# A change to a kernel

A Trainium2 kernel in raw Bass. Each change is traced through the code before it is run; then its result is given, and at the end why.

## The inputs

From the reference program:

~~~python
D_MODEL = 1024
BATCH = 1
SEQ = 256
DEPTH = 1
HEAD_DIM = 128
H_DELTA = D_MODEL // HEAD_DIM
DK_DELTA = HEAD_DIM
DV_DELTA = HEAD_DIM
CONV_WIDTH = 4
CHUNK = 64
H_DIFF = D_MODEL // HEAD_DIM
DH_DIFF = HEAD_DIM // 2
DV_DIFF = HEAD_DIM
Q_BLOCK = 128
N_BUCKETS = 32
MAX_DISTANCE = 128
N_EXPERTS = 32
TOP_K = 4
D_FF = D_MODEL
SWIGLU_LIMIT = 7.0
SWIGLU_ALPHA = 1.702
EXPERT_BLOCK = 256
EPS = 1e-6
W_DELTA_QK = H_DELTA * DK_DELTA
W_DELTA_V = H_DELTA * DV_DELTA
W_DIFF_QK = H_DIFF * 2 * DH_DIFF
W_DIFF_V = H_DIFF * DV_DIFF
CONV_CH = 2 * W_DELTA_QK + W_DELTA_V
IN_SPLITS = (W_DELTA_QK, W_DELTA_QK, W_DELTA_V, W_DELTA_V, H_DELTA, H_DELTA,
             W_DIFF_QK, W_DIFF_QK, W_DIFF_V, D_MODEL, D_MODEL)
D_IN = sum(IN_SPLITS)
kernel_name = 'hybrid_gdn_diffattn_moe_block'
_drawn_inputs = setup_inputs
def setup_inputs(seed: int = 0) -> dict:
    key = jax.random.key(seed)
    ks = jax.random.split(key, 24)
    def nrm(k, shape, scale):
        return scale * jax.random.normal(k, shape, jnp.float32)
    dt = jnp.exp(jax.random.uniform(ks[5], (DEPTH, H_DELTA), jnp.float32, math.log(1e-3), math.log(1e-1)))
    return {
        'x': nrm(ks[0], (BATCH, SEQ, D_MODEL), 1.0),
        'g_mix': 1.0 + nrm(ks[1], (DEPTH, D_MODEL), 0.02),
        'w_in': nrm(ks[2], (DEPTH, D_MODEL, D_IN), D_MODEL ** -0.5),
        'b_gate': nrm(ks[3], (DEPTH, 2, D_MODEL), 0.1),
        'conv_w': nrm(ks[4], (DEPTH, CONV_WIDTH, CONV_CH), CONV_WIDTH ** -0.5),
        'a_log': jnp.log(jax.random.uniform(ks[6], (DEPTH, H_DELTA), jnp.float32, 1.0, 16.0)),
        'dt_bias': dt + jnp.log(-jnp.expm1(-dt)),
        'g_delta_out': 1.0 + nrm(ks[7], (DEPTH, DV_DELTA), 0.02),
        'q_norm': 1.0 + nrm(ks[8], (DEPTH, DH_DIFF), 0.02),
        'k_norm': 1.0 + nrm(ks[9], (DEPTH, DH_DIFF), 0.02),
        'lambda_q1': nrm(ks[10], (DEPTH, DH_DIFF), 0.1),
        'lambda_k1': nrm(ks[11], (DEPTH, DH_DIFF), 0.1),
        'lambda_q2': nrm(ks[12], (DEPTH, DH_DIFF), 0.1),
        'lambda_k2': nrm(ks[13], (DEPTH, DH_DIFF), 0.1),
        'g_subln': 1.0 + nrm(ks[14], (DEPTH, DV_DIFF), 0.02),
        'rel_bias': nrm(ks[15], (N_BUCKETS, H_DIFF), 0.5),
        'w_o': nrm(ks[16], (DEPTH, D_MODEL, D_MODEL), D_MODEL ** -0.5),
        'g_ffn': 1.0 + nrm(ks[17], (DEPTH, D_MODEL), 0.02),
        'w_router': nrm(ks[18], (DEPTH, D_MODEL, N_EXPERTS), D_MODEL ** -0.5),
        'b_router': nrm(ks[19], (DEPTH, N_EXPERTS), 0.01),
        'w_up': nrm(ks[20], (DEPTH, N_EXPERTS, D_MODEL, 2 * D_FF), D_MODEL ** -0.5),
        'b_up': nrm(ks[21], (DEPTH, N_EXPERTS, 2 * D_FF), 0.02),
        'w_down': nrm(ks[22], (DEPTH, N_EXPERTS, D_FF, D_MODEL), D_FF ** -0.5),
        'b_down': nrm(ks[23], (DEPTH, N_EXPERTS, D_MODEL), 0.02),
    }
def setup_inputs(seed=0):
    import zlib
    import numpy as np
    out = dict(_drawn_inputs(seed))
    spreads = {}
    factors = {'lambda_q1': 5.385, 'b_up': 5.65, 'b_down': 6.483, 'g_delta_out': 3.145}
    for name, (base, spread) in spreads.items():
        noise = np.random.default_rng([zlib.crc32(name.encode()), seed]).standard_normal(out[name].shape)
        drawn = base * np.exp(spread * noise) if base else spread * noise
        out[name] = __import__('jax').numpy.asarray(drawn.astype(out[name].dtype))
    for name, factor in factors.items():
        out[name] = (out[name] * factor).astype(out[name].dtype)
    return out
~~~

## The kernel

This version passes the check below. Parts that the changes do not touch are left out, as marked.

~~~python
import math
from contextlib import ExitStack
import concourse.bass as bass
import numpy as np
from concourse import mybir
F32 = mybir.dt.float32
BF16 = mybir.dt.bfloat16
I32 = mybir.dt.int32
U32 = mybir.dt.uint32
ALU = mybir.AluOpType
ACT = mybir.ActivationFunctionType
AX_X = mybir.AxisListType.X
P = 128
EPS = 1e-6
LAM_INIT = 0.8 - 0.6 * math.exp(-0.3 * 0)
LIMIT = 7.0
ALPHA = 1.702
MAX_DISTANCE = 128
TOP_K = 4
SLOTS = 64
FUTURE = -1e30
def bucket_ranges(n_buckets, seq):
    exact = n_buckets // 2
    n = np.arange(seq)
    nf = np.maximum(n, 1).astype(np.float32)
    far = exact + (np.log(nf / exact) / math.log(MAX_DISTANCE / exact) * (n_buckets - exact)).astype(np.int32)
    b = np.where(n < exact, n, np.minimum(far, n_buckets - 1))
    return [(int(n[b == i].min()), int(n[b == i].max())) for i in range(n_buckets)]
def block_kernel(nc, x, g_mix, w_in, b_gate, conv_w, a_log, dt_bias, g_delta_out, q_norm, k_norm,
                 lambda_q1, lambda_k1, lambda_q2, lambda_k2, g_subln, rel_bias, w_o, g_ffn,
                 w_router, b_router, w_up, b_up, w_down, b_down, out):
    _, T, D = x.shape
    NB = T // P
    KC = D // P
    H = D // P
    E = w_router.shape[2]
    F = w_down.shape[2]
    NBUCK = rel_bias.shape[0]
    assert NB == 2 and KC == 8 and F == D and E == 32
    C_Q, C_K, C_V, C_Z, C_BA = 0, D, 2 * D, 3 * D, 4 * D
    C_QD = 4 * D + 2 * H
    C_KD, C_VD, C_GA, C_GB = C_QD + D, C_QD + 2 * D, C_QD + 3 * D, C_QD + 4 * D
    GROUPS = [C_K, C_Q, C_V, C_QD, C_KD, C_VD, C_Z, C_GA, C_GB]
    NPIECE = 2 * len(GROUPS)
    QD, KD, VD, Z, GA, GB = range(6)
    def w_place(n):
        return 7 + n % 3
    RING = [0, 1, 2, 3, 4, 5, 6, 9, 7, 8]
    NSLOT = len(RING)
    EARLY = {14: (0,), 15: (1,), 16: (2,), 17: (3, 4, 5)}
    NEARLY = 6
    SLABS = 6 * E
    per_slot = [(SLABS - i + NSLOT - 1) // NSLOT for i in range(NSLOT)]
    items_b = []
    for g in (QD, KD, VD, Z, GA):
        items_b += [(g, b, n) for n in range(2) for b in range(NB)]
    items_b += [(GB, b, n) for b in range(NB) for n in range(2)]
    no_b = {it: i for i, it in enumerate(items_b)}
    after = {}
    def put(i, *its):
        after.setdefault(i, []).extend(its)
    put(0, ("kt",))
# ... lines 63 to 86 left out
        put(22 + 2 * h, ("aw", h))
        put(23 + 2 * h, ("a2", h))
        put(24 + 2 * h, ("a3", h))
    for i in after:
        after[i].sort(key=lambda it: {"aw": 0, "a2": 0, "a1": 2}.get(it[0], 1))
    put(39, ("odn",))
    put(40, ("oan",))
    sched = []
    extra = {2: [("ba",)], 4: [("gc",)], 5: [("gr",)], 8: [("E",)], 12: [("nr", 0)], 19: [("kq", 0, 0)], 20: [("kq", 0, 1)],
             21: [("kq", 1, 0)], 22: [("kq", 1, 1)]}
    for t in range(24):
        sched.append(("tile", t))
        if 3 <= t < 19:
# ... lines 100 to 104 left out
    USES_A = {"kq", "kt", "vt", "n2", "y1", "y2", "y3", "yt", "s1", "o0", "ks", "qs", "o1"}
    nA = {it: i for i, it in enumerate([it for it in sched if it[0] in USES_A])}
    nB = {it: i for i, it in enumerate([it for it in sched if it[0] in ("qt", "ktd")])}
    ROOTS = ["x", "k", "qd", "kd", "oa", "od", "r0", "r1"]
    ctx = ExitStack()
    with ctx:
        ctx.enter_context(nc.allow_non_contiguous_dma(reason="small parameter vectors"))
        def sb(name, shape, dt=F32):
            return ctx.enter_context(nc.sbuf_tensor(name, shape, dt))
        def sem(name):
            return ctx.enter_context(nc.semaphore(name))
        ring = sb("ring", [P, NSLOT, 4 * D])
        xt = sb("xt", [P, NB, D])
        hT = sb("hT", [P, KC, T])
        buf_a = sb("buf_a", [P, 2 * D])
        buf_b = sb("buf_b", [P, 2 * D])
        buf_c = sb("buf_c", [P, 2 * D])
        consts = sb("consts", [P, 5, P])
        ident, tri, negm, gdor, gsubr = (consts[:, i, :] for i in range(5))
        bup3 = sb("bup3", [99, 2 * D], BF16)
        wrt = sb("wrt", [P, KC, E])
        brow = sb("brow", [P, E])
        tri_b = sb("tri_b", [P, P], BF16)
        ones_b = sb("ones_b", [P, P], BF16)
        iota_s = sb("iota_s", [P, P])
        iota_e = sb("iota_e", [P, E])
# ... lines 131 to 137 left out
        def heads_of(ap):
            return ap.rearrange("p (b h j) -> p b h j", b=NB, h=H)
        kqT = ring[:, 0, :].rearrange("p (h b s j) -> p h b s j", h=H, b=NB, s=2)
        Vp = heads_of(ring[:, 1, 0:2 * D])
        EP = heads_of(ring[:, 1, 2 * D:])
# ... lines 143 to 155 left out
        raw = ring[:, 5, 0:768].rearrange("p (i t) -> p i t", i=3)
        acc = ring[:, 5, 768:1536].rearrange("p (i t) -> p i t", i=3)
        sg = ring[:, 5, 1536:2304].rearrange("p (i t) -> p i t", i=3)
        sqb = ring[:, 5, 2304:3328].rearrange("p (i t) -> p i t", i=4)
        atq = ring[:, 5, 0:2 * D].rearrange("p (h t) -> p h t", h=H)
        atk = ring[:, 5, 2 * D:].rearrange("p (h t) -> p h t", h=H)
        bup_f = ring[0:97, 6, 0:2 * D]
        bup_t = ring[0:97, 6, 2 * D:3 * D].bitcast(BF16)
        M32 = ring[0:64, 6, 0:D].rearrange("p (c r) -> p c r", c=32)
        Tc = ring[0:64, 6, D:2 * D].rearrange("p (r s) -> p r s", r=32)
        Tc_f = ring[0:64, 6, D:2 * D]
        tmp32 = ring[0:64, 6, 2 * D:3 * D]
        lgt = [ring[:, 6, 768 * i:768 * (i + 1)].rearrange("p (m k) -> p m k", m=2) for i in range(2)]
        aw = [ring[:, 6, 1536 + 384 * i:1536 + 384 * (i + 1)] for i in range(2)]
        aT = [ring[:, 6, 2304 + 384 * i:2304 + 384 * (i + 1)].rearrange("p (k q) -> p k q", k=3) for i in range(2)]
        tmpg = [ring[:, 6, 3 * D + 512 * i:3 * D + 512 * (i + 1)] for i in range(2)]
        junk = ring[:, 3, 2 * D:3 * D]
        xn = buf_a[:, :].rearrange("p (b d) -> p b d", b=NB)
        qdt = xn
        OD = xn
        kdt = buf_b[:, :].rearrange("p (b d) -> p b d", b=NB)
        OA = kdt
        OA_h = heads_of(buf_b[:, :])
        OD_h = heads_of(buf_a[:, :])
        gz = buf_c[:, :].rearrange("p (b d) -> p b d", b=NB)
# ... lines 181 to 183 left out
        pb = ctx.enter_context(nc.psum_tensor("pb", [P, 8, 512], F32))
# ... lines 185 to 189 left out
        r_dram = nc.dram_tensor("t5_rows", [8, P, 384], F32)
        m_dram = nc.dram_tensor("m_blocks", [64, 1024], F32)
        t_dram = nc.dram_tensor("t_blocks", [64, 1024], F32)
        at = [0]
        def small(n=16):
            at[0] += n
            return sm[:, at[0] - n:at[0]]
        def small_bh():
            return small(16).rearrange("p (b h) -> p b h", b=2)
# ... lines 199 to 217 left out
        GT = moe2[:, 1536:1792]
# ... lines 219 to 240 left out
        s_ident, s_const = sem("identity_built"), sem("constants_built")
        s_bupld, s_bup, s_bgst = sem("b_up_loaded"), sem("b_up_split"), sem("gate_bias_terms_placed")
# ... lines 243 to 245 left out
        s_pj, s_pjf = sem("projections_done"), sem("projections_taken")
# ... lines 247 to 258 left out
        s_kds = sem("kd_scaled")
        s_lam = sem("lambda_ready")
        s_lg, s_nm, s_ex = sem("logits_done"), sem("row_max_ready"), sem("exp_done")
        s_aw, s_atr, s_aT = sem("attn_weights_ready"), sem("attn_transposed"), sem("attnT_ready")
        s_od, s_ode = sem("attn_output_done"), sem("attn_output_taken")
        s_oap, s_oar = sem("oa_squared"), sem("oa_reduced")
        s_gs, s_gm, s_gd = sem("gate_tanh_done"), sem("gate_product_done"), sem("gain_product_done")
        s_mix, s_mtr, s_mixT = sem("mix_ready"), sem("mix_transposed"), sem("mixT_ready")
        s_wo, s_x1 = sem("w_o_product_done"), sem("x1_ready")
        s_lr, s_top, s_tex, s_cho = sem("router_logits_done"), sem("top_values_ready"), sem("top_exp_done"), sem("choice_ready")
        s_cs, s_plan, s_gtt = sem("positions_summed"), sem("route_plan_ready"), sem("gates_transposed")
        s_ml, s_bdn, s_wrt = sem("moe_params_loaded"), sem("b_down_loaded"), sem("router_scaled")
        s_xtr1, s_x1T, s_xTl, s_zero, s_gpad = sem("x1_transposed"), sem("x1T_ready"), sem("last_x1T_ready"), sem("moe_tiles_zeroed"), sem("padded_gates_ready")
# ... lines 272 to 283 left out
        def w_piece(n):
            if n < NPIECE:
                c = GROUPS[n // 2] + 512 * (n % 2)
                return win[:, c:c + 512].rearrange("(k p) n -> p k n", p=P)
            return w_o[0][:, 512 * (n - NPIECE):512 * (n - NPIECE) + 512].rearrange("(k p) n -> p k n", p=P)
        def piece_at(n):
            return ring[:, w_place(n), :].rearrange("p (k n) -> p k n", n=512)
        def piece_count(n):
            return 16 * (n // 3 + 1)
        def slot(s):
            return ring[:, RING[s % NSLOT], :]
        def slab_count(r, s):
            return r * (16 * per_slot[s % NSLOT]) + 16 * (s // NSLOT + 1)
        @block.sync
        def _(sp):
            def slab(s):
                e, j = s // 6, s % 6
                if j < 4:
                    return w_up[0, e][j * 2 * P:(j + 1) * 2 * P, :].rearrange("(p c) n -> p (c n)", c=2)
                return w_down[0, e][(j - 4) * 4 * P:(j - 3) * 4 * P, :].rearrange("(p c) n -> p (c n)", c=4)
            def consumed(r, s):
                e, j = s // 6, s % 6
                if j == 3:
                    sp.wait_ge(s_up, r * E + e + 1)
                elif j == 5:
                    sp.wait_ge(s_dn, r * E + e + 1)
                else:
                    sp.wait_ge(s_sused, r * (4 * E) + 4 * e + (1, 2, 3, 0, 4)[j])
            def load(s):
                sp.dma_start(slot(s), slab(s)).then_inc(s_slab[s % NSLOT], 16)
            def front_dead(i):
                if RING[i] <= 2:
                    sp.wait_ge(s_psAf, nA[("o1",)] + 1)
                elif RING[i] in (4, 5):
                    sp.wait_ge(s_ode, H)
                elif RING[i] == 6:
                    sp.wait_ge(s_gm, 24 - 4 * 3)
                elif RING[i] == 3:
                    sp.wait_ge(s_oar, 1)
                    sp.wait_ge(s_ode, H)
                elif RING[i] >= 7:
                    sp.wait_ge(s_used, {9: 18, 7: 19, 8: 20}[RING[i]])
            for b in range(NB):
                sp.dma_start(xt[:, b, :], x[0, b * P:(b + 1) * P, :]).then_inc(s_x[b], 16)
            for n in range(NPIECE + 2):
                if n >= 3:
                    sp.wait_ge(s_used, n - 2)
                if n == 8:
# ... lines 332 to 336 left out
                    sp.wait_ge(s_mst, 16 * 8)
                    sp.wait_ge(s_bup, 1)
                    sp.dma_start(ring[0:64, 6, 0:D], m_dram.ap()).then_inc(s_m32, 16)
                sp.dma_start(piece_at(n), w_piece(n)).then_inc(s_piece[n % 3], 16)
                for s in EARLY.get(n, ()):
                    front_dead(s)
# ... lines 343 to 373 left out
        def _(pool):
            n = [0]
            def link(ins):
                n[0] += 1
                ins.then_inc(s_pool, 1)
                pool.wait_ge(s_pool, n[0])
            link(pool.memset(ident, 0.0))
            pool.affine_select(out=ident, in_=ident, compare_op=ALU.not_equal, fill=1.0, base=0, pattern=[[-1, P]], channel_multiplier=1).then_inc(s_ident, 1)
            for i in range(3):
                pool.dma_start(bup_f[32 * i:32 * i + 32, :], b_up[0]).then_inc(s_bupld, 16)
            pool.dma_start(bup_f[96:97, :], b_gate.rearrange("a g d -> a (g d)")).then_inc(s_bupld, 16)
            pool.dma_start(gdor, g_delta_out[0:1, :].to_broadcast([P, P])).then_inc(s_rows, 16)
            pool.dma_start(gsubr, g_subln[0:1, :].to_broadcast([P, P])).then_inc(s_rows, 16)
            pool.wait_ge(s_ident, 1)
            pool.memset(tri, 1.0)
            pool.memset(negm, 0.0)
            pool.memset(ones[:, :], 1.0)
# ... lines 391 to 402 left out
            pool.wait_ge(s_rbld, 16)
            pool.memset(rowbuf[:, T:384], FUTURE)
            for i, (lo, hi) in enumerate(bucket_ranges(NBUCK, T)):
                ins = pool.tensor_copy(rowbuf[:, T - 1 - hi:T - lo], rowbuf[:, 384 + i:385 + i].to_broadcast([8, hi - lo + 1]))
            link(ins)
            pool.dma_start(r_dram.ap(), rowbuf[:, None, 0:384].to_broadcast([8, P, 384])).then_inc(s_t5st, 16)
            pool.wait_ge(s_bupld, 16 * 4)
            for i in range(3):
                link(pool.tensor_copy(bup_t, bup_f))
                pool.dma_start(bup3[96 + i:97 + i, :], bup_t[96:97, :]).then_inc(s_bgst, 16)
                link(pool.tensor_copy(bup3[32 * i:32 * i + 32, :], bup_t[32 * i:32 * i + 32, :]))
                if i < 2:
                    pool.wait_ge(s_bgst, 16 * (i + 1))
                    link(pool.tensor_tensor(bup_f, bup_f, bup_t, ALU.subtract))
            pool.wait_ge(s_bgst, 16 * 3)
            pool.wait_ge(s_rows, 32)
            link(pool.tensor_scalar(gsubr, gsubr, 0.5 * (1.0 - LAM_INIT), None, ALU.mult))
            pool.sem_inc(s_bup, 1)
            for b in range(NB):
                ins = pool.memset(T0[:, b], 0.0)
            link(ins)
            pool.sem_inc(s_t0z, 1)
            pool.dma_start(gffn_pairs.rearrange("p (j c) -> p j c", c=2), g_ffn[0].rearrange("(j p c) -> p j c", p=P, c=2)).then_inc(s_ml, 16)
            pool.dma_start(wrt[:, :, :], w_router[0].rearrange("(c p) e -> p c e", p=P)).then_inc(s_ml, 16)
            pool.dma_start(brow[:, :], b_router[0:1, :].to_broadcast([P, E])).then_inc(s_ml, 16)
            pool.wait_ge(s_t5st, 16)
            pool.wait_ge(s_lam, 1)
# ... lines 430 to 440 left out
            for i, src in enumerate((qdt, kdt)):
                if i:
                    pool.wait_ge(s_red, 1)
                for j in range(4):
                    pool.wait_ge(s_pjf, 24 + 4 * i + j + 1)
                    _, b, n_ = items_b[4 * i + j]
                    pool.tensor_tensor(sq_c[:, b, 512 * n_:512 * n_ + 512], src[:, b, 512 * n_:512 * n_ + 512], src[:, b, 512 * n_:512 * n_ + 512], ALU.mult).then_inc(s_sqp, 1)
            for b in range(NB):
                pool.wait_ge(s_psAf, nA[(("o0",), ("o1",))[b]] + 1)
                pool.tensor_tensor(Mt[:, b], OA_h[:, b], OA_h[:, b], ALU.mult).then_inc(s_oap, 1)
            pool.wait_ge(s_gm, 4)
            for b in range(NB):
                pool.tensor_tensor(gz_h[:, b], gz_h[:, b], gdor[:, None, :].to_broadcast([P, H, P]), ALU.mult).then_inc(s_gd, 1)
            pool.wait_ge(s_mtr, 4)
            link(pool.memset(ys, 0.0))
            pool.memset(selg, 0.0).then_inc(s_zero, 1)
            for n_ in range(2):
                pool.dma_start(ys[64 * n_:64 * n_ + E, :], b_down[0][:, 512 * n_:512 * n_ + 512]).then_inc(s_bdn, 16)
        @block.scalar
        def _(act_e):
            sc = nc.scalar
            n = [0]
            def link(ins):
                n[0] += 1
                ins.then_inc(s_act, 1)
                act_e.wait_ge(s_act, n[0])
            act_e.dma_start(par_rows[0:96, :], conv_w[0].rearrange("w (t p) -> (w t) p", p=P)).then_inc(s_par, 16)
            for at_, src in ((0, g_mix), (8, g_ffn)):
                act_e.dma_start(rows2[at_:at_ + 8, :], src[0:1].rearrange("a (t p) -> (a t) p", p=P)).then_inc(s_par, 16)
            for i, src in enumerate((q_norm, k_norm)):
                for m in range(2):
                    act_e.dma_start(rows2[16 + i:17 + i, 64 * m:64 * m + 64], src[0:1, :]).then_inc(s_par, 16)
            for b in range(NB):
                act_e.wait_ge(s_x[b], 16)
                sc.activation(xn[:, b, :], xt[:, b, :], ACT.Square, accum_out=ss[:, b:b + 1]).then_inc(s_ss, 1)
            def root(name, y, w):
                act_e.wait_ge(s_var, ROOTS.index(name) + 1)
                sc.activation(y, w, ACT.Sqrt).then_inc(s_root, 1)
# ... lines 479 to 485 left out
            def tok2(ap):
                return ap.rearrange("p (b j) -> p b j", b=2)
            def silu_out(t):
                return vT[:, t - 16, :].rearrange("p (b j) -> p b j", b=2) if t >= 16 else kqT[:, t % 8, :, t // 8, :]
            def conv_tanh(t):
                act_e.wait_ge(s_conv, t + 1)
                if t >= 3:
                    act_e.wait_ge(s_silu, t - 2)
                sc.activation(sg[:, t % 3, :], acc[:, t % 3, :], ACT.Tanh).then_inc(s_sig, 1)
            def square(t):
                act_e.wait_ge(s_silu, t + 1)
                if t >= 4:
                    act_e.wait_ge(s_nmm, t - 3)
                sc.activation(tok2(sqb[:, t % 4, :]), silu_out(t), ACT.Square).then_inc(s_sq, 1)
            def takeA(it, dst, src=psA):
                act_e.wait_ge(s_psA, nA[it] + 1)
                sc.copy(dst, src).then_inc(s_psAf, 1)
            def take_turned_weights(h):
                act_e.wait_ge(s_atr, h + 1)
                if h >= 2:
                    act_e.wait_ge(s_od, h - 1)
                sc.copy(aT[h % 2], pb[:, 6, 0:3 * P].rearrange("p (k q) -> p k q", k=3)).then_inc(s_aT, 1)
            for it in sched:
# ... lines 509 to 561 left out
                    sc.copy(atq[:, :, b * P:(b + 1) * P], psB).then_inc(s_psBf, 1)
                elif it[0] == "pj" and it[2] == 1:
                    q = it[1]
                    g, b, n_ = items_b[q]
                    src = pb[:, q % 2, :]
                    cols = slice(512 * n_, 512 * n_ + 512)
                    act_e.wait_ge(s_pj, 24 + q + 1)
                    turned = [t for t in after.get(2 * q + 1, []) if t[0] == "a2"]
                    for t in turned:
                        take_turned_weights(t[1])
                    if g in (QD, KD):
                        sc.copy((qdt, kdt)[g][:, b, cols], src).then_inc(s_pjf, 1)
                    elif g == VD:
                        act_e.wait_ge(s_psAf, nA[("vt", 1)] + 1)
                        sc.copy(vd[:, b, cols], src).then_inc(s_pjf, 1)
                    else:
                        i = q - no_b[(Z, 0, 0)]
                        if i >= 2:
                            act_e.wait_ge(s_gm, i - 1)
                        if g == Z:
                            sc.activation(tmpg[i % 2], src, ACT.Tanh, scale=0.5)
                            if i == 0:
                                act_e.wait_ge(s_red, 2)
                            sc.mul(gz[:, b, cols], src, 0.25).then_inc(s_pjf, 1)
                        else:
                            sc.activation(tmpg[i % 2], src, ACT.Tanh, scale=0.5).then_inc(s_pjf, 1)
                elif it[0] == "a1":
                    h = it[1]
                    act_e.wait_ge(s_nm, h + 1)
                    l = lgt[h % 2]
                    e_, nm_ = es[:, h % 2], nmx[:, h % 2]
                    for i in range(2):
# ... lines 594 to 596 left out
                elif it[0] == "a3":
                    h = it[1]
                    act_e.wait_ge(s_od, h + 1)
                    for b in range(NB):
                        src = pb[:, 7, 256 * (h % 2) + b * P:256 * (h % 2) + (b + 1) * P]
                        sc.activation(junk[:, (h % 2) * 256 + b * P:(h % 2) * 256 + (b + 1) * P], src, ACT.Square, accum_out=odss[:, b, h:h + 1])
                    sc.copy(OD_h[:, :, h], pb[:, 7, 256 * (h % 2):256 * (h % 2) + 256].rearrange("p (b j) -> p b j", b=NB)).then_inc(s_ode, 1)
            def mix_taken(b, n_):
                act_e.wait_ge(s_mtr, 2 * b + n_ + 1)
                sc.copy(mixT[:, 4 * n_:4 * n_ + 4, b * P:(b + 1) * P], pb[:, 6 + n_, :].rearrange("p (c t) -> p c t", c=4)).then_inc(s_mixT, 1)
# ... lines 607 to 609 left out
            def half_squares(b, n_):
                act_e.wait_ge(s_x1, 2 * b + n_ + 1)
                sc.activation(moe2[:, 512 * n_:512 * n_ + 512], xt[:, b, 512 * n_:512 * n_ + 512], ACT.Square, accum_out=ssp[:, b, n_:n_ + 1]).then_inc(s_sst, 1)
            def take_turned(b, n_):
                act_e.wait_ge(s_xtr1, 2 * b + n_ + 1)
                sc.copy(x1T[:, 4 * n_:4 * n_ + 4, b * P:(b + 1) * P], pb[:, n_, :].rearrange("p (c t) -> p c t", c=4)).then_inc(s_x1T, 1)
# ... lines 616 to 627 left out
            def take_rows(k):
                act_e.wait_ge(s_gath, k + 1)
                act_e.wait_ge(s_xtr, k)
                sc.copy(xgt, pb[:, 3, :]).then_inc(s_xgt, 1)
# ... lines 632 to 651 left out
        def _(dve):
            v = nc.vector
            n = [0]
            def link(ins):
                n[0] += 1
                ins.then_inc(s_dve, 1)
                dve.wait_ge(s_dve, n[0])
            def roots(name, y, x_, w):
                v.reciprocal(w, x_).then_inc(s_var, 1)
                dve.wait_ge(s_root, ROOTS.index(name) + 1)
                link(v.tensor_tensor(w, y, y, ALU.mult))
                link(v.tensor_tensor(w, x_, w, ALU.mult))
                link(v.tensor_scalar(w, w, -0.5, 1.5, ALU.mult, ALU.add))
                link(v.tensor_tensor(y, y, w, ALU.mult))
# ... lines 666 to 676 left out
            for i in range(4):
                b, c0 = i // 2, 4 * (i % 2)
                dve.wait_ge(s_tr, i + 1)
                v.tensor_tensor(hT[:, c0:c0 + 4, b * P:(b + 1) * P], pb[:, 2 + i, :].rearrange("p (c t) -> p c t", c=4),
                                gmix_c[:, c0:c0 + 4, None].to_broadcast([P, 4, P]), ALU.mult).then_inc(s_hT, 1)
            def silu_out(t):
                return vT[:, t - 16, :].rearrange("p (b j) -> p b j", b=2) if t >= 16 else kqT[:, t % 8, :, t // 8, :]
            def tok2(ap):
                return ap.rearrange("p (b j) -> p b j", b=2)
            def conv(t):
                dve.wait_ge(s_pjf, t + 1)
                if t >= 3:
                    dve.wait_ge(s_silu, t - 2)
# ... lines 690 to 697 left out
                dve.wait_ge(s_conv, t + 1)
            def silu(t):
                dve.wait_ge(s_sig, t + 1)
                v.scalar_tensor_tensor(out=silu_out(t), in0=tok2(sg[:, t % 3, :]), scalar=1.0, in1=tok2(acc[:, t % 3, :]), op0=ALU.add, op1=ALU.mult).then_inc(s_silu, 1)
            def takeA(it):
                dve.wait_ge(s_psA, nA[it] + 1)
            def per_head(dst, col):
                for h in range(H):
                    ins = v.tensor_scalar(dst[:, h], psA[:, h], col[:, h:h + 1], None, ALU.mult)
                ins.then_inc(s_psAf, 1)
            for it in sched:
                if it[0] == "tile":
                    conv(it[1])
                    if it[1] >= 1:
                        silu(it[1] - 1)
                elif it[0] == "ba":
# ... lines 714 to 725 left out
                    link(v.scalar_tensor_tensor(out=gg, in0=ba_a, scalar=0.0, in1=t2, op0=ALU.max, op1=ALU.add))
                    v.scalar_tensor_tensor(out=gg, in0=gg, scalar=-1.0, in1=alog[:, None, :].to_broadcast([P, NB, H]), op0=ALU.mult, op1=ALU.mult).then_inc(s_ug, 1)
                    dve.wait_ge(s_lam, 2)
                    link(v.tensor_tensor(lamc[:, 0:1], lamv[:, 1:2], lamv[:, 0:1], ALU.subtract))
# ... lines 730 to 826 left out
                elif it[0] == "osum":
                    dve.wait_ge(s_oap, 2)
                    v.tensor_reduce(oss, Mt, AX_X, ALU.add).then_inc(s_oar, 1)
                    dve.wait_ge(s_oar, 1)
                    link(v.scalar_tensor_tensor(out=oss, in0=oss, scalar=1.0 / P, in1=qeps, op0=ALU.mult, op1=ALU.add))
                    roots("oa", so, oss, ow)
                elif it[0] == "odn":
                    dve.wait_ge(s_ode, H)
                    link(v.tensor_scalar(odss, odss, 1.0 / P, EPS, ALU.mult, ALU.add))
                    roots("od", rsd, odss, ow)
                    dve.wait_ge(s_bup, 1)
                    for b in range(NB):
                        for h in range(H):
                            ins = v.scalar_tensor_tensor(out=OD_h[:, b, h], in0=OD_h[:, b, h], scalar=rsd[:, b, h:h + 1], in1=gsubr, op0=ALU.mult, op1=ALU.mult)
                    link(ins)
                elif it[0] == "oan":
                    dve.wait_ge(s_gm, 8)
                    for b in range(NB):
                        for h in range(H):
                            ins = v.scalar_tensor_tensor(out=OA_h[:, b, h], in0=OA_h[:, b, h], scalar=so[:, b, h:h + 1], in1=gz_h[:, b, h], op0=ALU.mult, op1=ALU.mult)
                    link(ins)
                elif it[0] == "pj" and it[2] == 1 and it[1] >= no_b[(Z, 0, 0)]:
                    q = it[1]
                    g, b, n_ = items_b[q]
                    i = q - no_b[(Z, 0, 0)]
                    cols = slice(512 * n_, 512 * n_ + 512)
                    dve.wait_ge(s_pjf, 24 + q + 1)
                    if g == GA and b == 0 and n_ == 0:
                        dve.wait_ge(s_gd, 2)
                    if g == GB:
                        link(v.scalar_tensor_tensor(out=OD[:, b, cols], in0=tmpg[i % 2], scalar=1.0, in1=OD[:, b, cols], op0=ALU.add, op1=ALU.mult))
                        v.tensor_tensor(OD[:, b, cols], OD[:, b, cols], OA[:, b, cols], ALU.add).then_inc(s_mix, 1)
                        dve.sem_inc(s_gm, 1)
                    else:
                        v.scalar_tensor_tensor(out=gz[:, b, cols], in0=tmpg[i % 2], scalar=1.0, in1=gz[:, b, cols], op0=ALU.add, op1=ALU.mult).then_inc(s_gm, 1)
                elif it[0] == "a1":
                    h = it[1]
                    dve.wait_ge(s_lg, h + 1)
                    if h == 0:
                        dve.wait_ge(s_t5, 16)
                    l = lgt[h % 2]
# ... lines 868 to 889 left out
            def residual(b, n_):
                half_ = slice(512 * n_, 512 * n_ + 512)
                dve.wait_ge(s_wo, 2 * b + n_ + 1)
                v.tensor_tensor(xt[:, b, half_], xt[:, b, half_], pb[:, 2 + 2 * b + n_, :], ALU.add).then_inc(s_x1, 1)
            def inverse_rms(b):
                x_, y, w_ = ss[:, b:b + 1], rr[:, b:b + 1], rt2[:, b:b + 1]
                dve.wait_ge(s_sst, 2 * b + 2)
                link(v.tensor_scalar(x_, ssp[:, b, 0:1], 1.0 / D, EPS, ALU.mult, ALU.add))
                link(v.scalar_tensor_tensor(out=x_, in0=ssp[:, b, 1:2], scalar=1.0 / D, in1=x_, op0=ALU.mult, op1=ALU.add))
                v.reciprocal(w_, x_).then_inc(s_var, 1)
                dve.wait_ge(s_root, ROOTS.index(f"r{b}") + 1)
                link(v.scalar_tensor_tensor(out=w_, in0=y, scalar=x_, in1=y, op0=ALU.mult, op1=ALU.mult))
                link(v.tensor_scalar(w_, w_, -0.5, 1.5, ALU.mult, ALU.add))
                link(v.tensor_tensor(y, y, w_, ALU.mult))
            def choose(b):
                dve.wait_ge(s_lr, b + 1)
                link(v.scalar_tensor_tensor(out=lg[:, b, :], in0=pb[:, 6 + b, 0:E], scalar=rr[:, b:b + 1], in1=brow[:, :], op0=ALU.mult, op1=ALU.add))
                link(v.max(top8[:, b, :], lg[:, b, :]))
                link(v.max_index(idx_u[:, b, :], top8[:, b, :], lg[:, b, :]))
                link(v.tensor_copy(idxf[:, b, :], idx_u[:, b, :]))
                link(v.tensor_tensor(oh4[:, b], iota_e[:, None, :].to_broadcast([P, TOP_K, E]), idxf[:, b, 0:TOP_K, None].to_broadcast([P, TOP_K, E]), ALU.is_equal))
                v.tensor_reduce(chob[:, b, :], oh4[:, b].rearrange("p j e -> p e j"), AX_X, ALU.max).then_inc(s_cho, 1)
                v.tensor_scalar(t4[:, b:b + 1], top8[:, b, 0:1], -1.0, None, ALU.mult).then_inc(s_top, 1)
            def gates():
                dve.wait_ge(s_tex, NB)
                link(v.reciprocal(s4, s4))
                link(v.tensor_tensor(wtop, wtop, s4[:, :, None].to_broadcast([P, NB, TOP_K]), ALU.mult))
                dve.wait_ge(s_cho, NB)
                link(v.tensor_tensor(oh4, oh4, wtop[:, :, :, None].to_broadcast([P, NB, TOP_K, E]), ALU.mult))
                link(v.tensor_reduce(gat, oh4.rearrange("p b j e -> p b e j"), AX_X, ALU.add))
# ... lines 920 to 932 left out
            def select(col):
                for b in range(NB):
                    ins = v.tensor_scalar(sel[:, b, :], iota_s[:, 0:SLOTS], posm[:, b, col], rr[:, b:b + 1], ALU.is_equal, ALU.mult)
                ins.then_inc(s_sel, 1)
# ... lines 937 to 950 left out
            def take_gathered():
                v.tensor_tensor(xg.rearrange("p (h j) s -> p j h s", h=2), pb[:, 3, :].rearrange("p (j h s) -> p j h s", j=4, h=2),
                                gffn_pairs.rearrange("p (h j) -> p j h", h=2)[:, :, :, None].to_broadcast([P, 4, 2, SLOTS]), ALU.mult).then_inc(s_xg, 1)
# ... lines 954 to 995 left out
        def _(pe):
# ... lines 997 to 1008 left out
            def startA(it):
                if nA[it]:
                    pe.wait_ge(s_psAf, nA[it])
            def heads(it, lhs, rhs):
                startA(it)
                for h in range(H):
                    ins = mm(psA[:, h], lhs(h), rhs(h), start=True, stop=True)
                ins.then_inc(s_psA, 1)
            for it in sched:
                if it[0] == "tile":
                    t = it[1]
                    n = t // 4
                    if t >= 2:
                        pe.wait_ge(s_pjf, t - 1)
                    pe.wait_ge(s_piece[n % 3], piece_count(n))
                    w = piece_at(n)
                    for c in range(KC):
                        ins = mm(pb[:, t % 2, 0:T], w[:, c, (t % 4) * P:(t % 4) * P + P], hT[:, c, :], start=(c == 0), stop=(c == KC - 1))
                    ins.then_inc(s_pj, 1)
                    if t % 4 == 3:
                        pe.wait_ge(s_pj, t + 1)
                        pe.sem_inc(s_used, 1)
                elif it[0] == "pj":
                    q, hf = it[1], it[2]
                    g, b, n_ = items_b[q]
                    n = 6 + 2 * g + n_
                    if hf == 0:
                        pe.wait_ge(s_pjf, 24 + q - 1)
                        pe.wait_ge(s_piece[n % 3], piece_count(n))
                        if g >= GA:
                            if q == no_b[(GA, 0, 0)]:
                                pe.wait_ge(s_bup, 1)
                                pe.wait_ge(s_const, 1)
                            cols = slice(1024 * (g - GA) + 512 * n_, 1024 * (g - GA) + 512 * n_ + 512)
                            mm(pb[:, q % 2, :], ones_b[96:99, :], bup3[96:99, cols], start=True, stop=False)
                    for c in range(4 * hf, 4 * hf + 4):
                        ins = mm(pb[:, q % 2, :], hT[:, c, b * P:(b + 1) * P], piece_at(n)[:, c, :], start=(c == 0 and g < GA), stop=(c == KC - 1))
                    if hf:
                        ins.then_inc(s_pj, 1)
                        if b == 1:
                            pe.wait_ge(s_pj, 24 + q + 1)
                            pe.sem_inc(s_used, 1)
                elif it[0] == "nsum":
                    i = it[1]
                    pe.wait_ge(s_sq, i + 1)
                    if i == 0:
                        pe.wait_ge(s_const, 1)
                    for b in range(NB):
                        c = 432 * (i // 8) + b * H + i % 8
# ... lines 1058 to 1065 left out
                elif it[0] == "gc":
                    pe.wait_ge(s_ug, 1)
                    pe.wait_ge(s_const, 1)
                    for b in range(NB):
                        ins = mm(pb[:, 6, 416 + 8 * b:424 + 8 * b], tri, gg[:, b, :], start=True, stop=True)
# ... lines 1071 to 1168 left out
            def mix_turn(b, n_):
                pe.wait_ge(s_mix, 2 * b + n_ + 1)
                if b:
                    pe.wait_ge(s_mixT, n_ + 1)
                else:
                    pe.wait_ge(s_ode, H)
                for c in range(4):
                    ins = nc.tensor.transpose(pb[:, 6 + n_, c * P:(c + 1) * P], OD[:, b, 512 * n_ + c * P:512 * n_ + (c + 1) * P], ident)
                ins.then_inc(s_mtr, 1)
            def w_o_half(b, n_):
                if b == 0:
                    pe.wait_ge(s_piece[(NPIECE + n_) % 3], piece_count(NPIECE + n_))
                if n_ == 0:
                    pe.wait_ge(s_mixT, 2 * b + 2)
                for c in range(KC):
                    if b and n_ and c == 4:
                        turn(1, 0)
                    ins = mm(pb[:, 2 + 2 * b + n_, :], mixT[:, c, b * P:(b + 1) * P], piece_at(NPIECE + n_)[:, c, :], start=(c == 0), stop=(c == KC - 1))
                ins.then_inc(s_wo, 1)
            def turn(b, n_):
                pe.wait_ge(s_x1, 2 * b + n_ + 1)
                if b:
                    pe.wait_ge(s_x1T, n_ + 1)
                for c in range(4):
                    ins = nc.tensor.transpose(pb[:, n_, c * P:(c + 1) * P], xt[:, b, 512 * n_ + c * P:512 * n_ + (c + 1) * P], ident)
                ins.then_inc(s_xtr1, 1)
            def route(b, n_):
                if b and n_:
                    pe.wait_ge(s_xTl, 1)
                else:
                    pe.wait_ge(s_x1T, 2 * b + n_ + 1)
                for c in range(4 * n_, 4 * n_ + 4):
                    ins = mm(pb[:, 6 + b, 0:E], x1T[:, c, b * P:(b + 1) * P], wrt[:, c, :], start=(c == 0), stop=(c == KC - 1))
                if n_:
                    ins.then_inc(s_lr, 1)
            def awake(n, bank=2):
                for _ in range(n):
                    mm(pb[:, bank, :], ones_b[0:96, :], bup3[0:96, 0:512], start=True, stop=True)
            mix_turn(0, 0)
            mix_turn(0, 1)
            w_o_half(0, 0)
            mix_turn(1, 0)
            w_o_half(0, 1)
            mix_turn(1, 1)
            pe.wait_ge(s_wo, 2)
# ... lines 1214 to 1233 left out
            mm(pb[:, 0, 128:160], ones_b[:, :], chob[:, 0, :], start=True, stop=False)
            mm(pb[:, 0, 128:160], ones_b[:, :], chob[:, 1, :], start=False, stop=True).then_inc(s_cs, 1)
            awake(4)
            pe.wait_ge(s_bdn, 32)
# ... lines 1238 to 1240 left out
            def open_sums(b):
                for n_ in range(2):
                    mm(pb[:, 4 + 2 * b + n_, :], zero_l, zero_r, start=True, stop=True, skip_group_check=True)
            def gather():
                for b in range(NB):
                    for n_ in range(2):
                        ins = mm(pb[64 * n_:64 * n_ + 64, 3, :], sel[:, b, :], xt[:, b, 512 * n_:512 * n_ + 512], start=(b == 0), stop=(b == NB - 1), skip_group_check=True)
                ins.then_inc(s_gath, 1)
            def turn_rows():
                for j in range(4):
                    ins = nc.tensor.transpose(pb[:, 3, j * P:(j + 1) * P], xgt[:, 2 * P * (j // 2) + j % 2:2 * P * (j // 2) + 2 * P:2], ident)
                ins.then_inc(s_xtr, 1)
            def combine():
                for b in range(NB):
                    for n_ in range(2):
                        rows = slice(64 * n_, 64 * n_ + 64)
                        ins = mm(pb[:, 4 + 2 * b + n_, :], GT[rows, b * P:(b + 1) * P], ys[rows, :], start=False, stop=True, skip_group_check=True)
                return ins
            def gather_turned():
                for c in range(KC):
                    rows = slice(2 * P * (c // 2) + c % 2, 2 * P * (c // 2) + 2 * P, 2)
                    at_ = (2 * (c % 4) + c // 4) * SLOTS
                    for b in range(NB):
                        ins = mm(pb[:, 3, at_:at_ + SLOTS], xt[:, b, rows], sel[:, b, :], start=(b == 0), stop=(b == NB - 1))
                return ins
# ... lines 1266 to 1330 left out
_INS = ["x", "g_mix", "w_in", "b_gate", "conv_w", "a_log", "dt_bias", "g_delta_out", "q_norm", "k_norm",
        "lambda_q1", "lambda_k1", "lambda_q2", "lambda_k2", "g_subln", "rel_bias", "w_o", "g_ffn",
        "w_router", "b_router", "w_up", "b_up", "w_down", "b_down"]
def kernel(**inputs):
# ... lines 1335 to 1338 left out
    for name in _INS:
        a = np.ascontiguousarray(inputs[name])
        arrays[f"in_{name}_dram"] = a
        args.append(nc.dram_tensor(f"in_{name}_dram", a.shape, mybir.dt.from_np(a.dtype), kind="ExternalInput").ap())
    o = nc.dram_tensor("out_dram", inputs["x"].shape, F32, kind="ExternalOutput").ap()
# ... lines 1344 to 1347 left out
~~~

## The check

Each version is built for the chip and then run in the instruction-level simulator with its race detector on. The run must end, and the outputs must be finite and agree with the reference within bounds. A version can fail by a data race, a semaphore race, a deadlock, NaN or inf, wrong values, a read of memory that it has not written, or a refusal by the build. The simulator fills memory that was never written with NaN and refuses most reads of bytes that still belong to an earlier tile.

## Change 1, to the kernel above

~~~diff
--- before.py
+++ after.py
@@ -45,10 +45,10 @@
     QD, KD, VD, Z, GA, GB = range(6)
     def w_place(n):
         return 7 + n % 3
-    RING = [0, 1, 2, 3, 4, 5, 6, 9, 7, 8]
+    RING = [0, 1, 2, 4, 5, 6, 9, 3, 7, 8]
     NSLOT = len(RING)
-    EARLY = {14: (0,), 15: (1,), 16: (2,), 17: (3, 4, 5)}
-    NEARLY = 6
+    EARLY = {14: (0,), 15: (1,), 16: (2,), 17: (3, 4)}
+    NEARLY = 5
     SLABS = 6 * E
     per_slot = [(SLABS - i + NSLOT - 1) // NSLOT for i in range(NSLOT)]
     items_b = []
@@ -90,7 +90,7 @@
     for i in after:
         after[i].sort(key=lambda it: {"aw": 0, "a2": 0, "a1": 2}.get(it[0], 1))
     put(39, ("odn",))
-    put(40, ("oan",))
+    put(41, ("oan",))
     sched = []
     extra = {2: [("ba",)], 4: [("gc",)], 5: [("gr",)], 8: [("E",)], 12: [("nr", 0)], 19: [("kq", 0, 0)], 20: [("kq", 0, 1)],
              21: [("kq", 1, 0)], 22: [("kq", 1, 1)]}
@@ -121,7 +121,7 @@
         buf_c = sb("buf_c", [P, 2 * D])
         consts = sb("consts", [P, 5, P])
         ident, tri, negm, gdor, gsubr = (consts[:, i, :] for i in range(5))
-        bup3 = sb("bup3", [99, 2 * D], BF16)
+        bup3 = sb("bup3", [96, 2 * D], BF16)
         wrt = sb("wrt", [P, KC, E])
         brow = sb("brow", [P, E])
         tri_b = sb("tri_b", [P, P], BF16)
@@ -159,8 +159,8 @@
         sqb = ring[:, 5, 2304:3328].rearrange("p (i t) -> p i t", i=4)
         atq = ring[:, 5, 0:2 * D].rearrange("p (h t) -> p h t", h=H)
         atk = ring[:, 5, 2 * D:].rearrange("p (h t) -> p h t", h=H)
-        bup_f = ring[0:97, 6, 0:2 * D]
-        bup_t = ring[0:97, 6, 2 * D:3 * D].bitcast(BF16)
+        bup_f = ring[0:96, 6, 0:2 * D]
+        bup_t = ring[0:96, 6, 2 * D:3 * D].bitcast(BF16)
         M32 = ring[0:64, 6, 0:D].rearrange("p (c r) -> p c r", c=32)
         Tc = ring[0:64, 6, D:2 * D].rearrange("p (r s) -> p r s", r=32)
         Tc_f = ring[0:64, 6, D:2 * D]
@@ -170,6 +170,7 @@
         aT = [ring[:, 6, 2304 + 384 * i:2304 + 384 * (i + 1)].rearrange("p (k q) -> p k q", k=3) for i in range(2)]
         tmpg = [ring[:, 6, 3 * D + 512 * i:3 * D + 512 * (i + 1)] for i in range(2)]
         junk = ring[:, 3, 2 * D:3 * D]
+        gbias = ring[:, 3, 0:2 * D].rearrange("p (g d) -> p g d", g=2)
         xn = buf_a[:, :].rearrange("p (b d) -> p b d", b=NB)
         qdt = xn
         OD = xn
@@ -262,6 +263,7 @@
         s_aw, s_atr, s_aT = sem("attn_weights_ready"), sem("attn_transposed"), sem("attnT_ready")
         s_od, s_ode = sem("attn_output_done"), sem("attn_output_taken")
         s_oap, s_oar = sem("oa_squared"), sem("oa_reduced")
+        s_gbl, s_gba = sem("gate_bias_loaded"), sem("gate_bias_added")
         s_gs, s_gm, s_gd = sem("gate_tanh_done"), sem("gate_product_done"), sem("gain_product_done")
         s_mix, s_mtr, s_mixT = sem("mix_ready"), sem("mix_transposed"), sem("mixT_ready")
         s_wo, s_x1 = sem("w_o_product_done"), sem("x1_ready")
@@ -317,10 +319,9 @@
                 elif RING[i] in (4, 5):
                     sp.wait_ge(s_ode, H)
                 elif RING[i] == 6:
-                    sp.wait_ge(s_gm, 24 - 4 * 3)
+                    sp.wait_ge(s_gm, 12)
                 elif RING[i] == 3:
-                    sp.wait_ge(s_oar, 1)
-                    sp.wait_ge(s_ode, H)
+                    sp.wait_ge(s_gba, 8)
                 elif RING[i] >= 7:
                     sp.wait_ge(s_used, {9: 18, 7: 19, 8: 20}[RING[i]])
             for b in range(NB):
@@ -381,7 +382,6 @@
             pool.affine_select(out=ident, in_=ident, compare_op=ALU.not_equal, fill=1.0, base=0, pattern=[[-1, P]], channel_multiplier=1).then_inc(s_ident, 1)
             for i in range(3):
                 pool.dma_start(bup_f[32 * i:32 * i + 32, :], b_up[0]).then_inc(s_bupld, 16)
-            pool.dma_start(bup_f[96:97, :], b_gate.rearrange("a g d -> a (g d)")).then_inc(s_bupld, 16)
             pool.dma_start(gdor, g_delta_out[0:1, :].to_broadcast([P, P])).then_inc(s_rows, 16)
             pool.dma_start(gsubr, g_subln[0:1, :].to_broadcast([P, P])).then_inc(s_rows, 16)
             pool.wait_ge(s_ident, 1)
@@ -406,15 +406,12 @@
                 ins = pool.tensor_copy(rowbuf[:, T - 1 - hi:T - lo], rowbuf[:, 384 + i:385 + i].to_broadcast([8, hi - lo + 1]))
             link(ins)
             pool.dma_start(r_dram.ap(), rowbuf[:, None, 0:384].to_broadcast([8, P, 384])).then_inc(s_t5st, 16)
-            pool.wait_ge(s_bupld, 16 * 4)
+            pool.wait_ge(s_bupld, 16 * 3)
             for i in range(3):
                 link(pool.tensor_copy(bup_t, bup_f))
-                pool.dma_start(bup3[96 + i:97 + i, :], bup_t[96:97, :]).then_inc(s_bgst, 16)
                 link(pool.tensor_copy(bup3[32 * i:32 * i + 32, :], bup_t[32 * i:32 * i + 32, :]))
                 if i < 2:
-                    pool.wait_ge(s_bgst, 16 * (i + 1))
                     link(pool.tensor_tensor(bup_f, bup_f, bup_t, ALU.subtract))
-            pool.wait_ge(s_bgst, 16 * 3)
             pool.wait_ge(s_rows, 32)
             link(pool.tensor_scalar(gsubr, gsubr, 0.5 * (1.0 - LAM_INIT), None, ALU.mult))
             pool.sem_inc(s_bup, 1)
@@ -448,6 +445,8 @@
             for b in range(NB):
                 pool.wait_ge(s_psAf, nA[(("o0",), ("o1",))[b]] + 1)
                 pool.tensor_tensor(Mt[:, b], OA_h[:, b], OA_h[:, b], ALU.mult).then_inc(s_oap, 1)
+            pool.wait_ge(s_oar, 1)
+            pool.dma_start(gbias, b_gate.to_broadcast([P, 2, D])).then_inc(s_gbl, 16)
             pool.wait_ge(s_gm, 4)
             for b in range(NB):
                 pool.tensor_tensor(gz_h[:, b], gz_h[:, b], gdor[:, None, :].to_broadcast([P, H, P]), ALU.mult).then_inc(s_gd, 1)
@@ -565,7 +564,8 @@
                     g, b, n_ = items_b[q]
                     src = pb[:, q % 2, :]
                     cols = slice(512 * n_, 512 * n_ + 512)
-                    act_e.wait_ge(s_pj, 24 + q + 1)
+                    if g < GA:
+                        act_e.wait_ge(s_pj, 24 + q + 1)
                     turned = [t for t in after.get(2 * q + 1, []) if t[0] == "a2"]
                     for t in turned:
                         take_turned_weights(t[1])
@@ -576,7 +576,7 @@
                         sc.copy(vd[:, b, cols], src).then_inc(s_pjf, 1)
                     else:
                         i = q - no_b[(Z, 0, 0)]
-                        if i >= 2:
+                        if g == Z and i >= 2:
                             act_e.wait_ge(s_gm, i - 1)
                         if g == Z:
                             sc.activation(tmpg[i % 2], src, ACT.Tanh, scale=0.5)
@@ -584,7 +584,8 @@
                                 act_e.wait_ge(s_red, 2)
                             sc.mul(gz[:, b, cols], src, 0.25).then_inc(s_pjf, 1)
                         else:
-                            sc.activation(tmpg[i % 2], src, ACT.Tanh, scale=0.5).then_inc(s_pjf, 1)
+                            act_e.wait_ge(s_gba, i - 3)
+                            sc.activation(tmpg[i % 2], tmpg[i % 2], ACT.Tanh, scale=0.5).then_inc(s_gs, 1)
                 elif it[0] == "a1":
                     h = it[1]
                     act_e.wait_ge(s_nm, h + 1)
@@ -701,6 +702,19 @@
                 v.scalar_tensor_tensor(out=silu_out(t), in0=tok2(sg[:, t % 3, :]), scalar=1.0, in1=tok2(acc[:, t % 3, :]), op0=ALU.add, op1=ALU.mult).then_inc(s_silu, 1)
             def takeA(it):
                 dve.wait_ge(s_psA, nA[it] + 1)
+            def gate_product(q):
+                g, b, n_ = items_b[q]
+                i = q - no_b[(Z, 0, 0)]
+                cols = slice(512 * n_, 512 * n_ + 512)
+                dve.wait_ge(s_gs, i - 3)
+                if g == GA:
+                    if i == 4:
+                        dve.wait_ge(s_gd, 2)
+                    v.scalar_tensor_tensor(out=gz[:, b, cols], in0=tmpg[i % 2], scalar=1.0, in1=gz[:, b, cols], op0=ALU.add, op1=ALU.mult).then_inc(s_gm, 1)
+                else:
+                    link(v.scalar_tensor_tensor(out=OD[:, b, cols], in0=tmpg[i % 2], scalar=1.0, in1=OD[:, b, cols], op0=ALU.add, op1=ALU.mult))
+                    v.tensor_tensor(OD[:, b, cols], OD[:, b, cols], OA[:, b, cols], ALU.add).then_inc(s_mix, 1)
+                    dve.sem_inc(s_gm, 1)
             def per_head(dst, col):
                 for h in range(H):
                     ins = v.tensor_scalar(dst[:, h], psA[:, h], col[:, h:h + 1], None, ALU.mult)
@@ -850,15 +864,21 @@
                     g, b, n_ = items_b[q]
                     i = q - no_b[(Z, 0, 0)]
                     cols = slice(512 * n_, 512 * n_ + 512)
-                    dve.wait_ge(s_pjf, 24 + q + 1)
-                    if g == GA and b == 0 and n_ == 0:
-                        dve.wait_ge(s_gd, 2)
-                    if g == GB:
-                        link(v.scalar_tensor_tensor(out=OD[:, b, cols], in0=tmpg[i % 2], scalar=1.0, in1=OD[:, b, cols], op0=ALU.add, op1=ALU.mult))
-                        v.tensor_tensor(OD[:, b, cols], OD[:, b, cols], OA[:, b, cols], ALU.add).then_inc(s_mix, 1)
-                        dve.sem_inc(s_gm, 1)
+                    if g == Z:
+                        dve.wait_ge(s_pjf, 24 + q + 1)
+                        v.scalar_tensor_tensor(out=gz[:, b, cols], in0=tmpg[i % 2], scalar=1.0, in1=gz[:, b, cols], op0=ALU.add, op1=ALU.mult).then_inc(s_gm, 1)
                     else:
-                        v.scalar_tensor_tensor(out=gz[:, b, cols], in0=tmpg[i % 2], scalar=1.0, in1=gz[:, b, cols], op0=ALU.add, op1=ALU.mult).then_inc(s_gm, 1)
+                        dve.wait_ge(s_pj, 24 + q + 1)
+                        if i == 4:
+                            dve.wait_ge(s_pjf, 24 + q)
+                            dve.wait_ge(s_gbl, 16)
+                        dve.wait_ge(s_gm, i - 1)
+                        v.tensor_tensor(tmpg[i % 2], pb[:, q % 2, :], gbias[:, g - GA, cols], ALU.add).then_inc(s_gba, 1)
+                        dve.sem_inc(s_pjf, 1)
+                        if i >= 5:
+                            gate_product(q - 1)
+                        if i == 11:
+                            gate_product(q)
                 elif it[0] == "a1":
                     h = it[1]
                     dve.wait_ge(s_lg, h + 1)
@@ -1035,14 +1055,8 @@
                     if hf == 0:
                         pe.wait_ge(s_pjf, 24 + q - 1)
                         pe.wait_ge(s_piece[n % 3], piece_count(n))
-                        if g >= GA:
-                            if q == no_b[(GA, 0, 0)]:
-                                pe.wait_ge(s_bup, 1)
-                                pe.wait_ge(s_const, 1)
-                            cols = slice(1024 * (g - GA) + 512 * n_, 1024 * (g - GA) + 512 * n_ + 512)
-                            mm(pb[:, q % 2, :], ones_b[96:99, :], bup3[96:99, cols], start=True, stop=False)
                     for c in range(4 * hf, 4 * hf + 4):
-                        ins = mm(pb[:, q % 2, :], hT[:, c, b * P:(b + 1) * P], piece_at(n)[:, c, :], start=(c == 0 and g < GA), stop=(c == KC - 1))
+                        ins = mm(pb[:, q % 2, :], hT[:, c, b * P:(b + 1) * P], piece_at(n)[:, c, :], start=(c == 0), stop=(c == KC - 1))
                     if hf:
                         ins.then_inc(s_pj, 1)
                         if b == 1:
@@ -1204,6 +1218,8 @@
             def awake(n, bank=2):
                 for _ in range(n):
                     mm(pb[:, bank, :], ones_b[0:96, :], bup3[0:96, 0:512], start=True, stop=True)
+            pe.wait_ge(s_bup, 1)
+            pe.wait_ge(s_const, 1)
             mix_turn(0, 0)
             mix_turn(0, 1)
             w_o_half(0, 0)
~~~

### Trace

1. The diff in order.
 - `RING` becomes `[0,1,2,4,5,6,9,3,7,8]`; `EARLY[17]` becomes `(3, 4)`; `NEARLY` is 5.
 - `("oan",)` moves from 40 to 41.
 - `bup3`, `bup_f` and `bup_t` shrink to 96 partitions.
 - New `gbias` is `ring[:, 3, 0:2*D]`; new semaphores are `s_gbl` and `s_gba`; `s_gs` comes into use.
 - sync: place 6 still waits `s_gm` 12; place 3 now waits `s_gba` 8.
 - pool: the `b_gate` row load and the three row DMAs with their `s_bgst` waits go; `s_bupld` target is 48; a broadcast load of `gbias` is added after `s_oar`.
 - scalar: for GA and GB the `s_pj` wait goes; tanh works in place on `tmpg`, waits `s_gba`, increments `s_gs`.
 - vector: new `gate_product`; DVE reads PSUM bank `q % 2`, adds `gbias`, increments `s_gba`, then `s_pjf` by `sem_inc`.
 - tensor: the bias matmul goes; `start=(c == 0)`; two waits are added before `mix_turn`.

2. Ring order. Index 3 is place 4 and index 4 is place 5, both waiting `s_ode` 8. Index 5 is place 6, index 6 place 9, index 7 place 3, then 7 and 8. The map `{9: 18, 7: 19, 8: 20}` is keyed by place, so the permutation does not disturb it. Pieces 17, 18, 19 sit in 9, 7, 8 and are consumed in that order, agreeing with the counts.

3. b_up split. `bupld` now counts three loads, 48. Each `link` waits for its own Pool instruction, so `bup_t` is complete before the copy into `bup3` and that copy is complete before `bup_t` is rewritten. The dropped `s_bgst` waits guarded only the dropped row DMAs. Partition starts 0, 32 and 64 fit in 96. `awake` still reads `bup3[0:96]`, and the removed PE waits on `s_bup` and `s_const` return before `mix_turn`. This closes.

4. `gbias` bytes. Is place 3 free when the load is issued? Pool waits `s_oar` 1, set when the reduction of `Mt` completes; `junk` occupies 2D to 3D, beyond `gbias`. The placement of `Mt` is in a left-out line, as is the position of `osum`; neither is guessed. The source `[1, 2, D]` broadcasts to `[P, 2, D]`, matching the view. DVE waits `s_gbl` 16 at i = 4 before the first read. Place 3 is refilled after `s_gba` 8, carried by the eighth add itself. The dropped `s_ode` wait for `junk` is carried through DVE: `odn` waits `s_ode` 8 and precedes that add.

5. `tmpg` trips, with i = q − 12.
 - i = 4: DVE waits `s_gm` 3, so Z product 2 has left `tmpg[0]`; add gives `s_gba` 1. ACT waits `i - 3` = 1, then `s_gs` 1.
 - i = 5: waits `s_gm` 4; add into `tmpg[1]`; then `gate_product(16)` waits `s_gs` 1 and brings `s_gm` to 5.
 - i = 6: waits `s_gm` 5, so `tmpg[0]` is free.
 - i = 8: the add, then `gate_product(19)`, bringing `s_gm` to 8.
 - i = 11: waits 10, adds, runs products 22 and 23; `s_gm` ends at 12.
 No cycle shows: ACT needs the add of the same i, and DVE needs the tanh of i − 1.

6. Does `oan` still follow its gate products? It waits `s_gm` 8, reached in trip (20, 1), index 41. The lines that expand `after` are left out; by the dictionary's name, the items follow index 41. The first GB product, at i = 9, then reads `OA` after `oan`, whose last instruction is linked. At 40 the wait would have stood before its only producer, which accounts for the move.

7. `s_gm` for GB uses `dve.sem_inc(s_gm, 1)` right after the unlinked second instruction. Is `tmpg` protected? The only `tmpg` read is in the first instruction, which is linked. So the count is sound for the `tmpg` rewrite and for the refill of place 6.

8. `s_pjf` from two engines. ACT increments it through q = 15; DVE increments from q = 16. At i = 4, `dve.wait_ge(s_pjf, 24 + q)` is 40, all ACT increments. The PE targets therefore have one possible set of increments each.

9. What does DVE's increment of `s_pjf` say about the bank? The lines are
 `v.tensor_tensor(tmpg[i % 2], pb[:, q % 2, :], gbias[:, g - GA, cols], ALU.add).then_inc(s_gba, 1)`
 `dve.sem_inc(s_pjf, 1)`.
 The completion increment goes to `s_gba`. Between the add and `sem_inc` there is no wait on `s_gba`. The Trainium skill's PSUM page says semaphore operations run on the sequencer, which waits only for earlier instructions to be dispatched, so such an increment can fire while the engine instruction is in flight. Program order on DVE therefore does not make `s_pjf` a statement that the bank has been read. In the old code ACT's activation carried `s_pjf` itself. PE's own idiom, `pe.wait_ge(s_pj, t + 1)` before `pe.sem_inc(s_used, 1)`, has the wait missing here.

10. Is the bank rewritten under that count alone? Take q = 20, bank 0, i = 8. DVE issues the add over `pb[:, 0, :]`, then `s_pjf` goes from 44 to 45. PE at q = 22, hf 0, waits `s_pjf` 24 + 22 − 1 = 45 and `s_piece` for n = 6 + 10 + 0 = 16, then issues a `start=True` matmul into `pb[:, 0, :]`. Piece 16 was already consumed by q = 20, so its wait adds nothing. PE does not wait on `s_gba`, `s_gs` or `s_gm`. `b == 1` gives only a wait on PE's own `s_pj`.

11. Could another edge order it? For q = 16 and 17, attention items may bring a later DVE completion to PE. By their indices the attention items end at 38 (`a3` of head 7), and index 44 is after them. `mix_turn` and its `s_mix` wait come later in PE's stream. No printed PE wait between the q = 20 add and the q = 22 matmul depends on that add's completion. The same holds for 21 and 23 in bank 1. In time PE usually has q = 21 to work through, so values may well come out right; the ordering is still missing.

12. Operand legality: the add has one PSUM and one SBUF input with fp32 output, and the in-place tanh is fp32 SBUF. Both are allowed. Without the bias matmul, `start=(c == 0)` opens each group once.

13. Weighing: the counts, the ring permutation and the `gbias` lifetime hold on the printed lines. The fault is the detached `s_pjf` increment, which leaves a DVE read and a PE write of the same PSUM bank unordered. The race detector is expected to report it; the remaining doubt is whether the simulator treats `sem_inc` as following the add's completion, or whether `osum` sits too late.

Verdict before the run: it fails with a data race (chance of passing: 21 in 100).

### Result

The version failed with a data race.

~~~text
PsumBankConflict: PSUM bank conflict (core 0): PE WRITE(pb) and the earlier DVE READ(pb) both use PSUM bank 0, partitions 0-31, and nothing orders them: the earlier instruction is DVE instruction #460 and engine PE is only synchronized with DVE instructions through #459.
Prior Instruction I-2763 : DVE TensorTensor wait:S[gate_product_done]>=5 out=[dt.float32@ring_set+27648:[[40960, 128], [1, 512]]] in=[dt.float32@pb_set:[[4096, 128], [1, 512]], dt.float32@ring_set+12800:[[40960, 128], [1, 512]]] op=AluOpType.add  update:S[gate_bias_added]++1
Current Instruction I-3997 :  PE Matmult wait:S[w_piece_loaded_1]>=96 out=[dt.float32@pb_set:[[4096, 128], [1, 512]]] in=[dt.float32@ring_set+32768:[[40960, 128], [1, 512]], dt.float32@hT_set:[[2048, 128], [1, 128]]] start_tensor_calc=True stop_tensor_calc=False tile_size=(128, 128) tile_position=(0, 0) 
~~~

## Trying a fix

Step 9 found it, with step 10's pair one turn earlier: DVE #460, waiting `s_gm` 5, is the q = 18 add; the PE matmul, whose `s_piece[1]` wait is 96, opens q = 20 in bank 0. The detached `s_pjf` needs a `s_gba` wait before it.

~~~diff
--- before.py
+++ after.py
@@ -875,4 +875,5 @@
                         dve.wait_ge(s_gm, i - 1)
                         v.tensor_tensor(tmpg[i % 2], pb[:, q % 2, :], gbias[:, g - GA, cols], ALU.add).then_inc(s_gba, 1)
+                        dve.wait_ge(s_gba, i - 3)
                         dve.sem_inc(s_pjf, 1)
                         if i >= 5:
~~~

The add of trip i brings `s_gba` to i - 3, so waiting for that count places each `s_pjf` increment after the bank read, for all eight gate trips. No other engine has to move for the wait to end, so no deadlock comes with it. The detached `s_gm` increment follows a linked read of `tmpg` and stays sound. The residual risk is a later fault hidden by this stop, likely in left-out users of place 3. Chance of passing: 86 in 100.

The patched version passed the check.

The run confirms that, with the `s_gba` wait in place, the bank conflict is gone and no hidden fault shows in this check; the patched version was not run on a chip. The patch cures the fault. DVE gives up issuing its next instruction while the add is in flight; the rest of the change stays. The forecast's worry about place 3 was a guess at left-out lines, and nothing came of it.

## Why change 1 failed

The deciding rule is from the Trainium skill's PSUM page: a semaphore operation on the sequencer waits for dispatch of earlier instructions, not for their completion. Before the change the tanh on ACT, which read the bank, carried `s_pjf` itself. The same page makes the early increment a real hazard on a chip, with a collision or overwritten data possible; how often it would strike was not measured.

The trace in hindsight. Step 9 decided it, and step 10 worked the same pattern on a pair two trips later than the one reported. Step 13's doubt whether the simulator treats `sem_inc` as following the add's completion is settled: it does not. Its doubt about `osum`, and what step 4 left open about `Mt`, are settled for the check only, since the patched version keeps the same `gbias` load. Steps 4, 6 and 11 leaned on left-out lines (`Mt`, the expansion of `after`, the attention items); why the q = 16 add was not the one reported cannot be read from the print.

To carry over. When a PSUM read moves to another engine, check that something orders the next matmul into that bank after the read's completion: an increment carried by the reading instruction, one issued after a wait on its completion, or another edge to the matmul. A standalone `sem_inc` after the read, with no such wait, does not do so by itself.
